# A change to a kernel

A Trainium2 kernel in raw Bass. Each change is traced through the code before it is run; then its result is given, and at the end why.

## The inputs

From the reference program:

~~~python
D_MODEL = 1024
BATCH = 1
SEQ = 512
DEPTH = 2
HEAD_DIM = 64
N_EVEN = (DEPTH + 1) // 2
N_ODD = DEPTH // 2
NORM_EPS = 1e-6
D_FF = ((8 * D_MODEL // 3 + 255) // 256) * 256
POOL_WINDOWS = (2, 4, 8, 16)
POOL_GROUPS = len(POOL_WINDOWS)
POOL_WIDTH = D_MODEL // 4
POOL_GC = POOL_WIDTH // POOL_GROUPS
ATTN_Q_HEADS = (3 * D_MODEL // 4) // HEAD_DIM
ATTN_KV_HEADS = ATTN_Q_HEADS // 3
GQA_GROUP = ATTN_Q_HEADS // ATTN_KV_HEADS
WINDOW = 128
ATTN_BLOCK = 128
ROPE_THETA = 10000.0
EVEN_IN = POOL_WIDTH + (ATTN_Q_HEADS + 2 * ATTN_KV_HEADS) * HEAD_DIM
EVEN_MIX = POOL_WIDTH + ATTN_Q_HEADS * HEAD_DIM
CONV_CH = D_MODEL // 2
CONV_K = 31
SSM_INNER = D_MODEL
SSM_HEAD_DIM = 64
SSM_HEADS = SSM_INNER // SSM_HEAD_DIM
SSM_GROUPS = 4
SSM_STATE = 128
SSM_CONV = 4
SSM_CHUNK = 128
SSM_XBC = SSM_INNER + 2 * SSM_GROUPS * SSM_STATE
ODD_IN = 2 * CONV_CH + SSM_INNER + SSM_XBC + 2 * SSM_HEADS
ODD_MIX = CONV_CH + SSM_INNER
GRID_W = 64
Q_BLOCK = 128
EPS = 1e-6
def setup_inputs(seed=0):
    out = dict(first_inputs(seed))
    for name, value in second_inputs(seed + 1).items():
        if name != "x":
            out[name + "_2"] = value
    return out
def setup_inputs(seed=0):
    import zlib
    import numpy as np
    out = dict(_drawn_inputs(seed))
    spreads = {}
    factors = {'ev_sink': 8.0,
     'cv_ln_b': 4.383,
     'ssm_conv_b': 2.782,
     'q_norm_g_2': 7.412,
     'k_norm_g_2': 7.501,
     'q_a_norm_g_2': 5.779}
    for name, (base, spread) in spreads.items():
        noise = np.random.default_rng([zlib.crc32(name.encode()), seed]).standard_normal(out[name].shape)
        drawn = base * np.exp(spread * noise) if base else spread * noise
        out[name] = jnp.asarray(drawn.astype(out[name].dtype))
    for name, factor in factors.items():
        out[name] = (out[name] * factor).astype(out[name].dtype)
    return out
~~~

## The kernel

This version passes the check below. Parts that the changes do not touch are left out, as marked.

~~~python
from contextlib import ExitStack
import concourse.bass as bass
import numpy as np
from concourse import mybir
P = 128
S = 512
D = 1024
KD = D // P
F = 2816
NF = F // P
EPS = 1e-6
RING = 6
# ... lines 13 to 15 left out
SUMS_B, SPREAD_B = 1, 3
SHORT = ("even", "odd", "mix2")
PIECES = 4
PIECE = 256
OPEN, WHOLE = 3, 2
FIRST = OPEN + WHOLE
SUM_K, FACTOR_K = 0, 4
DOWN = (8, 8, 6)
ACCS = 5
STAT, SPREAD = 5, 6
TURNED, HEADS = 5, (4, 7)
BEHIND = 3
F2 = 4096
NH = F2 // 2 // P
HD = 64
NEG = -1e30
POOL_W, Q_HEADS, KV_HEADS = 256, 12, 4
EVEN_PAIRS = [(0, 3), (1, 4), (2, 5), (6, 9), (7, 10), (8, 11)]
EVEN_ORDER = [("lin", 0), ("lin", 1), ("lin", 2), ("lin", 3), ("lin", 4), ("rot", 2), ("rot", 3)]
for _i in range(5, 10):
    EVEN_ORDER += [("lin", _i)] + ([("grp", (_i - 7) // 2)] if _i in (7, 9) else []) + [("rot", _i - 1)]
EVEN_ORDER += [("val", 0), ("rot", 9), ("val", 1), ("turn", 0), ("turn", 1)]
CONV_K, CONV_T = 31, 4
# ... lines 39 to 44 stand in the diff
RAWS = 5
QK = 96
ALU = mybir.AluOpType
ACT = mybir.ActivationFunctionType
F32 = mybir.dt.float32
F32R = mybir.dt.float32r
class Counts:
    def __init__(self):
        self.blocks = 0
        self.tiles = 0
        self.hidden = 0
        self.sums = 0
        self.squares = 0
        self.norms = 0
        self.xr = 0
        self.xn = 0
        self.units = 0
        self.heads = 0
        self.rounded = 0
        self.marks = {}
    def at(self, name):
        return self.marks.get(name, 0)
    def copy(self):
# ... lines 68 to 82 left out
    def link(self, ins):
        self.eng.wait_ge(self.sem, self.step(ins))
def build(nc, t, stop=99):
    with ExitStack() as ctx:
# ... lines 87 to 108 left out
        g_lo, = over("work", ("g_lo", [P, CONV_T, S], F32R))
        work = sb("work", [P, KD, S])
        sq = work[:, 6:8, :]
        factor = sqsum[:]
        sig, h = work[:, 0:2, :], work[:, 2:4, :]
        pbuf = work[:].rearrange("p (g a) s -> p g a s", a=2)
        raw = work[:, 2:6, :]
# ... lines 116 to 122 left out
        odd_fixed = [("o_tab", [P, 2 + 2 * P], F32), ("o_small", [P, 234], F32), ("o_a", [32, 2], F32),
                     ("o_r", [32, S], F32), ("o_dt", [P, 4, 32], F32), ("o_nr", [P, 4, 32], F32),
# ... lines 125 to 127 left out
        o_tab, o_small, o_a, o_r, o_dt, o_nr, o_mask, identb, o_r3, o_part, o_pick, o_x, o_b, o_c, o_xt, o_z, o_g, o_cv = over(
            "hh", *odd_fixed, ("o_xt", [P, 4, D], F32), ("o_z", [P, KD, S], F32), ("o_g", [P, CONV_T, S], F32),
            ("o_cv", [P, CONV_T, S], F32))
        y_lo, _, z_hi, g_hi = over("hh", *[(n + "_", s, d) for n, s, d in odd_fixed[:-2]], ("y_lo", [P, 2, SG, S], F32R),
                                   ("gap1", [P, 4, D], F32), ("z_hi", [P, KD, S], F32R), ("g_hi", [P, CONV_T, S], F32R))[-4:]
        o_y = over("hh", *[(n + "__", s, d) for n, s, d in odd_fixed], ("gap1_", [P, 4, D], F32), ("o_y", [P, KD, S], F32))[-1]
        o_at, o_bt, o_ct, o_kt = (work[:, 6, q * P:(q + 1) * P] for q in range(4))
        o_ln = work[:, 7, 0:P]
# ... lines 136 to 139 left out
        b_tab, b_small, c_hi, c_lo, b_qk, b_va, b_rot, _, b_qn, b_qr, b_kn, b_kr, b_vb = over(
            "hh", *tab2, *head2, *mid2, ("b_qn", [P, 4, S], F32), ("b_qr", [P, 2, S], F32), ("b_kn", [P, 4, S], F32),
            ("b_kr", [P, S], F32), ("b_vb", [P, 4, S], F32))
        (ya_hi, ya_lo, b_turned, yb_hi, yb_lo, mm_hi, mm_lo) = over(
            "hh", *[(n + "_", s, d) for n, s, d in tab2], ("ya_hi", [P, 4, S], F32R), ("ya_lo", [P, 4, S], F32R),
# ... lines 145 to 157 left out
        blocks_done, acc_drained = sem("blocks_done"), sem("acc_drained")
# ... lines 159 to 177 left out
        a_ready, glu_done, xbc_done, z_done = sem("a_ready"), sem("glu_done"), sem("xbc_done"), sem("z_done")
# ... lines 179 to 181 left out
        dt_arg, dt_exp, dt_log, steps_ready = sem("dt_arg"), sem("dt_exp"), sem("dt_log"), sem("steps_ready")
# ... lines 183 to 199 left out
        def drained(n):
            return ACCS + n + 1
# ... lines 202 to 224 left out
        def idle_pe(pe, to, n):
            for _ in range(n):
# ... lines 227 to 241 left out
        def spread(pe, c, to=SPREAD):
# ... lines 243 to 302 left out
        def tail_square_act(act, c, e, h, y=None):
            if y is not None:
                act.wait_ge(acc_drained, drained(e.tiles - 2 + h))
# ... lines 306 to 318 left out
        def grow_dve(dve, ch, e, gain, y, added, short, low):
# ... lines 320 to 322 left out
            def scaled(i):
                h, k = divmod(i, KD)
# ... lines 325 to 332 left out
            for i in range(2 * KD):
                h, k = divmod(i, KD)
# ... lines 335 to 339 left out
                if i == (5 if short else 6):
                    post_rstd_dve(dve, e, 1)
                    dve.wait_ge(acc_drained, drained(e.tiles - 1))
# ... lines 343 to 346 left out
        def last_dve(dve, e, gain, y, added):
            tail_copy_dve(dve, e, 0, y, added)
            post_rstd_dve(dve, e, 0)
            def scaled(i):
                h, k = divmod(i, KD)
# ... lines 352 to 358 left out
            for i in range(2 * KD):
                h, k = divmod(i, KD)
# ... lines 361 to 368 left out
                if i == 6:
                    post_rstd_dve(dve, e, 1)
                    dve.wait_ge(acc_drained, drained(e.tiles - 1))
                if i == KD - 1:
                    scaled(i + 1)
        def last_pool(pool, e):
            for i in range(0, 2 * KD, 2):
                h, k = divmod(i, KD)
# ... lines 377 to 380 left out
        def pre_dve(dve, ch, e, gain, prev):
# ... lines 382 to 384 left out
            def low(i):
                h, k = divmod(i, KD)
# ... lines 387 to 396 left out
            for k in range(1, KD):
                ins = dve.tensor_tensor(sqsum[:], work[:, 0, :] if k == 1 else sqsum[:], work[:, k, :], ALU.add)
# ... lines 399 to 404 left out
        def pre_act(act, e, gain, first, y=None, short=False):
# ... lines 406 to 412 left out
            for i in range(2 * KD):
                h, k = divmod(i, KD)
# ... lines 415 to 420 left out
                act.activation(work[:, k, half(h)], x[:, k, half(h)], ACT.Square).then_inc(x_squared, 1)
# ... lines 422 to 433 left out
        def pre_pe(pe, e, first, opened):
# ... lines 435 to 442 left out
            def high(i, tiles):
                h, k = divmod(i, KD)
# ... lines 445 to 448 left out
            def low(i, tiles):
                h, k = divmod(i, KD)
# ... lines 451 to 498 left out
        def squares_pool(pool, ch, src, which, ready, done=None):
# ... lines 500 to 532 left out
        def y_act(act, c, m, y):
            act.wait_ge(sum_used, c.sums + m + 1)
            act.wait_ge(acc_drained, drained(c.tiles + m))
# ... lines 536 to 578 left out
        def ffn_act(act, c, e):
            B, T, H = c.blocks, c.tiles, c.hidden
            for n in range(NF):
                for j in (2 * n, 2 * n + 1):
                    round_ahead(act, B + j)
                act.wait_ge(acc_drained, drained(T + 2 * n))
# ... lines 585 to 590 left out
        def ffn_dve(dve, ch, c):
            B, T, H = c.blocks, c.tiles, c.hidden
            for n in range(NF):
# ... lines 594 to 601 left out
                dve.wait_ge(acc_drained, drained(T + 2 * n + 1))
# ... lines 603 to 614 left out
        def stream_sp(sp, g, arr, n, at=None, then=None):
# ... lines 616 to 752 left out
        def attend_act(act, c, units, turned):
            n = len(units)
            for s in range(n + BEHIND + 2):
# ... lines 756 to 762 left out
                if s < n:
# ... lines 764 to 768 left out
                    if u["nsink"] is not None:
                        act.activation(r[:, 6:8], r[:, 6:8], ACT.Exp)
                    for side in range(2):
                        scale = u["scale"] if u["col"] is None else stat[:, 0, u["col"] + side:u["col"] + side + 1]
                        ins = act.activation(pbuf[:, g % 4, side, 0:u["keys"]], scores[g % 2][:, side, 0:u["keys"]], ACT.Exp,
# ... lines 774 to 809 left out
        e_vt = work[:, 0:2, :]
# ... lines 811 to 827 left out
        def even_pe(pe, c, e):
            k = Counts()
            k.blocks = c.blocks + FIRST
            for n, (kind, i) in list(enumerate(EVEN_ORDER))[FIRST:]:
                tile = c.tiles + n
                out = bank[tile % ACCS][:]
                if kind in ("lin", "val"):
                    project(pe, k, tile, [xs_of(xh, xl, KD)])
                elif kind == "turn":
                    pe.wait_ge(acc_drained, acc_free(tile))
                    pe.wait_ge(acc_drained, drained(c.tiles + EVEN_ORDER.index(("val", i))))
# ... lines 839 to 851 left out
            pe.wait_ge(acc_drained, drained(c.tiles + len(EVEN_ORDER) - 1))
# ... lines 853 to 874 left out
        def even_act(act, c):
            g = c.blocks
            for n, (kind, i) in enumerate(EVEN_ORDER):
                if kind in ("lin", "val"):
# ... lines 879 to 881 left out
                if kind == "lin" and i >= 2:
                    act.wait_ge(blocks_done, block_done(g - 1))
                    act.activation(raw[:, i % 4, :], bank[(c.tiles + n) % ACCS][:], ACT.Copy).then_inc(raw_copied, 1)
                if kind == "grp":
                    act.wait_ge(acc_drained, drained(c.tiles + n))
# ... lines 887 to 891 left out
        def even_dve(dve, ch, c):
# ... lines 893 to 902 left out
            def pools(i):
                dve.wait_ge(acc_drained, drained(c.tiles + 1))
# ... lines 905 to 915 left out
            for n, (kind, i) in enumerate(EVEN_ORDER):
                src = bank[(c.tiles + n) % ACCS][:]
                if kind == "lin" and i < 2:
# ... lines 919 to 924 left out
                elif kind == "lin":
# ... lines 926 to 929 left out
                elif kind == "rot":
# ... lines 931 to 935 left out
                    dve.wait_ge(acc_drained, drained(c.tiles + n))
                    dve.tensor_tensor(e_qk[:, i - 2, :], e_qk[:, i - 2, :], tmp[:, i % 2, :], ALU.add)\
                       .then_inc(rotated, 1)
                elif kind == "grp":
                    side += 1
                    dve.wait_ge(side_done, side)
                    dve.wait_ge(rotated, sum(k == "rot" for k, _ in EVEN_ORDER[:n]))
                    dve.tensor_scalar(tmp[:, i, :], src, e_small[:, i:i + 1], None, ALU.mult).then_inc(acc_drained, 1)
                    dve.wait_ge(pool_rounded, i + 1)
                    dve.tensor_tensor(m_lo[:, i, :], tmp[:, i, :], m_hi[:, i, :].bitcast(F32), ALU.subtract)\
                       .then_inc(pool_split, 1)
                    dve.wait_ge(pool_split, i + 1)
                elif kind == "turn":
                    side += 1
                    dve.wait_ge(side_done, side)
                    dve.tensor_copy(e_v[:, i, :], src).then_inc(acc_drained, 1)
                else:
                    dve.wait_ge(blocks_done, block_done(c.blocks + 10 + i))
                    dve.tensor_tensor(e_vt[:, i, :], src, factor, ALU.mult).then_inc(acc_drained, 1)
                    if i == 0:
                        constants()
            dve.wait_ge(acc_drained, drained(c.tiles + len(EVEN_ORDER) - 1))
            dve.wait_ge(rotated, 8)
            attend_dve(dve, ch, c, even_units(), even_turned)
            k = c.copy()
            k.tiles += len(EVEN_ORDER)
            out_dve(dve, ch, k, 1, c.blocks + 12, y)
        SIGN, BACK, MASK_F, MASK_B = 0, 1, 2, 2 + P
# ... lines 964 to 977 stand in the diff
                sp.wait_ge(blocks_done, block_done(c.blocks - 1))
                sp.dma_start(o_tab[:], t["tab_odd"]).then_inc(odd_loaded, 16)
                sp.dma_start(o_small[:], t["od_small"]).then_inc(odd_loaded, 16)
            stream_sp(sp, c.blocks, t["od_in"], ODD_LINS, RING - 1, tables)
            g = c.blocks + ODD_LINS
            for m in range(KD):
                for b, nk in enumerate((8, 4)):
                    load(sp, g + 2 * m + b, t["od_out"][m][:, b * 1024:b * 1024 + nk * P])
        def odd_pool(pool, c):
            g = c.blocks + ODD_LINS
            loaded = CONV_AT + AHEAD + 1
            stream_pool(pool, c.blocks, loaded)
            pool.wait_ge(g_made, 1)
            ch, series = Chain(pool, conv_tap), Chain(pool, series_step)
            ch.link(conv(pool, 3, TAPS[0], o_cv[:, 3, :]))
            for q, j in enumerate(TAPS[1:]):
                d = j - CONV_K // 2
                a, b = max(0, -d), min(S, S - d)
                pool.wait_ge(conv_product, q + 1)
                ch.link(pool.tensor_tensor(o_cv[:, 3, a:b], o_cv[:, 3, a:b], o_product[:, q % 2, a + d:b + d], ALU.add))
# ... lines 998 to 1015 stand in the diff
            pool.wait_ge(acc_drained, drained(c.tiles + len(ORDER_ODD) - 1))
            for i in range(1, CONV_T):
                pool.wait_ge(conv_copied, min(i + 1, CONV_T - 1))
                if i > 1:
                    pool.wait_ge(conv_added, i - 1)
                pool.tensor_tensor(o_sum, o_cv[:, 0, :] if i == 1 else o_sum, o_cv[:, i, :], ALU.add).then_inc(conv_added, 1)
            stream_pool(pool, g, RING)
            pool.wait_ge(norm_copied, 1)
            for i in range(CONV_T):
                pool.tensor_tensor(o_cv[:, i, :], o_cv[:, i, :], tmp[:, 0, :], ALU.subtract).then_inc(centered, 1)
            squares_pool(pool, ch, o_cv, range(CONV_T), lambda i: (centered, i + 1), conv_squared)
            pool.wait_ge(squares_summed, c.squares + 1)
            squares_pool(pool, ch, o_x, range(4), lambda j: (gated, j + 1))
            pool.wait_ge(norm_copied, 2)
            for i in range(CONV_T):
                pool.tensor_tensor(o_cv[:, i, :], o_cv[:, i, :], tmp[:, 1, :], ALU.mult).then_inc(normed, 1)
            squares_pool(pool, ch, o_x, range(4, KD), lambda j: (gated, j + 1), y_summed)
            stream_pool(pool, g + RING, 2 * KD - RING)
        TAPS = [CONV_K // 2] + [j for j in range(CONV_K) if j != CONV_K // 2]
        def tap_weight(i, j):
            return o_small[:, CW + i * CONV_K + j:CW + i * CONV_K + j + 1]
        def conv(eng, i, j, out):
            d = j - CONV_K // 2
            w = tap_weight(i, j)
            if d == 0:
                return eng.tensor_scalar(out, o_g[:, i, :], w, o_small[:, CB_ + i:CB_ + i + 1], ALU.mult, ALU.add)
            a, b = max(0, -d), min(S, S - d)
            return eng.scalar_tensor_tensor(out=out[:, a:b], in0=o_g[:, i, a + d:b + d], scalar=w,
                                            in1=out[:, a:b], op0=ALU.mult, op1=ALU.add)
        def odd_end(c):
            c.blocks += ODD_LINS + 2 * KD
            c.tiles += len(ORDER_ODD)
# ... lines 1048 to 1058 left out
        def odd_pe(pe, c, e):
            k = c.copy()
            k.blocks += FIRST
            rows = work[0:32, 2, :]
            for at, (kind, n) in enumerate(ORDER_ODD):
                tile = c.tiles + at
                out = bank[tile % ACCS]
                if kind == "lin":
# ... lines 1067 to 1070 left out
                if kind == "turn":
                    half, q = divmod(n, 4)
                    pe.wait_ge(xbc_done, 4 * half + 4)
# ... lines 1074 to 1077 left out
                pe.wait_ge(*{"ta": (dt_arg, 1), "tb": (steps_ready, 1), "tc": (steps_ready, 2)}[kind])
                for q in range(4):
                    tok = slice(q * P, (q + 1) * P)
                    if kind == "tb":
                        mm = pe.matmul(out[0:32, tok], o_dt[:, q, :], ident[:], start=True, stop=True)
                    else:
                        mm = pe.transpose(out[:, q * 32:(q + 1) * 32], rows[:, tok] if kind == "ta" else o_r[:, tok], ident[0:32, 0:32])
                mm.then_inc(side_done, 1)
            T = c.tiles + len(ORDER_ODD)
            cb, outs, decays = scan_banks(T)
            pe.wait_ge(acc_drained, drained(T - 2))
# ... lines 1089 to 1091 left out
            def group(u):
                grp, st = divmod(u, 4)
# ... lines 1094 to 1098 left out
            def scan(p, half):
                head, st = units[2 * p]
                out, wide = bank[outs[head // 2 % 2]], S - st * P
                if half == 0:
# ... lines 1103 to 1105 left out
                    if p == 1:
                        pe.wait_ge(acc_drained, drained(T - 1))
# ... lines 1108 to 1116 left out
            for s in range(n + LAG):
# ... lines 1118 to 1121 left out
                u, late = divmod(s + 1, 4)
# ... lines 1123 to 1135 left out
                if s < n:
# ... lines 1137 to 1144 left out
                    for d, (lo, hi, mask) in enumerate(((st * P, S, o_mask[:, 0, :]), (0, (st + 1) * P, o_mask[:, 1, :]))):
                        row = d * SH + head
# ... lines 1147 to 1152 left out
                if s >= LAG:
                    scan(*divmod(s - LAG, 2))
# ... lines 1155 to 1157 left out
            def y_part(j, m):
                b, at = divmod(CONV_T + j, 8)
# ... lines 1160 to 1182 left out
            pe.wait_ge(w_rest, B + 6)
            for q in range(CONV_T + KD):
                if q >= CONV_T:
                    pe.wait_ge(xl_ready, c.xn + q - CONV_T + 1)
                b, at = divmod(q, 8)
                mm = three(pe, bank[(T + 2) % ACCS][:], (B + 4 + b) % RING, at, hi[q], lo[q], q == 0, q == CONV_T + KD - 1)
            mm.then_inc(blocks_done, 2)
            k.blocks, k.tiles = B + 6, T + 3
            out_pe(pe, k, e, [(hi[0:8], lo[0:8]), (hi[8:], lo[8:])], 3)
        def odd_act(act, c):
            act.wait_ge(odd_loaded, 32)
            act.activation(o_a[:, 0:1], o_small[0:32, ALOG:ALOG + 1], ACT.Exp).then_inc(a_ready, 1)
            B, T = c.blocks, c.tiles
            def product(q):
                if q >= 2:
                    act.wait_ge(conv_tap, q)
                act.activation(o_product[:, q % 2, :], o_g[:, 3, :], ACT.Copy, scale=tap_weight(3, TAPS[q + 1]))\
                   .then_inc(conv_product, 1)
            for at, (kind, n) in enumerate(ORDER_ODD):
                if kind == "turn":
                    half, q = divmod(n, 4)
                    act.wait_ge(turns_done, n + 1)
                    act.activation(o_xt[:, q, half * S:(half + 1) * S], bank[(T + at) % ACCS][:], ACT.Copy).then_inc(x_turned, 1)
# ... lines 1206 to 1213 stand in the diff
                if n:
                    round_ahead(act, B + n)
                if n >= CONV_AT:
                    if n == CONV_AT:
# ... lines 1218 to 1229 stand in the diff
                elif n > 2 * CONV_T + 16:
                    i = n - 2 * CONV_T - 17
                    if i == KD - 1:
# ... lines 1233 to 1242 stand in the diff
            y_k.squares += 1
            y_k.add("std", 1)
            decays = scan_banks(T + len(ORDER_ODD))[2]
            def round_y(j):
                act.wait_ge(gated, j + 1)
                act.activation(z_hi[:, j, :], o_x[:, j, :], ACT.Copy, scale=o_small[:, NG + j:NG + j + 1]).then_inc(y_rounded, 1)
            def gate_g(i):
                act.wait_ge(normed, CONV_T)
                if i >= 2:
                    act.wait_ge(g_split, i - 1)
                act.activation(tmp[:, i % 2, :], o_cv[:, i, :], ACT.Silu, bias=o_small[:, LB + i:LB + i + 1],
                               scale=o_small[:, LG + i:LG + i + 1]).then_inc(g_silu, 1)
                act.wait_ge(g_silu, i + 1)
                act.activation(g_hi[:, i, :], tmp[:, i % 2, :], ACT.Copy).then_inc(g_rounded, 1)
            act.activation(red[:, 0, 11:12], meancol[:, 0:1], ACT.Exp)
            for i in range(CONV_T - 1):
                act.wait_ge(conv_made, i + 1)
                act.activation(o_cv[:, i, :], bank[DWC + i][:], ACT.Copy).then_inc(conv_copied, 1)
            round_ahead(act, B + LAST)
            for s, (head, st) in enumerate(ssm_units()):
                act.wait_ge(decays_spread, s + 1)
                if s >= WEIGHTS:
                    act.wait_ge(scanned, s - WEIGHTS + 1)
                wide = S - st * P
                e = o_e[:, s % WEIGHTS, :]
                act.activation(e[:, 0:wide], bank[decays[s % 2][0]][:, st * P:S], ACT.Exp, bias=o_nr[:, st, head:head + 1])
                act.activation(e[:, wide:640], bank[decays[s % 2][1]][:, 0:(st + 1) * P], ACT.Exp,
                               bias=o_nr[:, st, SH + head:SH + head + 1]).then_inc(exps_ready, 1)
# ... lines 1271 to 1275 left out
            act.wait_ge(acc_drained, drained(T + len(ORDER_ODD) - 1))
# ... lines 1277 to 1287 left out
            k.tiles = T + len(ORDER_ODD)
            out_act(act, k, 2, B + LAST, o_y, 1)
        def odd_dve(dve, ch, c):
            B, T = c.blocks, c.tiles
            dve.wait_ge(odd_loaded, 32)
            ch.link(dve.tensor_copy(o_mask[:, 0, :], o_tab[:, MASK_F:MASK_F + P]))
            ch.link(dve.tensor_copy(o_mask[:, 1, :], o_tab[:, MASK_B:MASK_B + P]))
            ch.link(dve.tensor_copy(identb[:], ident[:]))
            dve.wait_ge(a_ready, 1)
            ch.link(dve.tensor_scalar(o_a[:, 1:2], o_a[:, 0:1], -1.0, None, ALU.mult))
            for q in range(3):
                ch.link(dve.tensor_copy(o_pick[32 * q:32 * (q + 1), :], ident[0:32, 0:32]))
            taps = [(i, j) for j in TAPS for i in (0, 1)] + [(2, j) for j in TAPS]
            last = {}
            def tap():
                if not taps:
                    return
                i, j = taps.pop(0)
                if i in last:
                    dve.wait_ge(dve_step, last[i])
                ins = conv(dve, i, j, bank[DWC + i][:])
                if j == TAPS[-1]:
                    ins.then_inc(conv_made, 1)
                else:
                    last[i] = ch.step(ins)
            A, Bq, C, Dq = (work[0:32, q, :] for q in (2, 3, 4, 5))
            side = c.at("side")
# ... lines 1315 to 1320 stand in the diff
                if kind == "ta":
                    dve.wait_ge(side_done, side + 1)
                    dve.tensor_copy(o_at, src[:, 0:P]).then_inc(acc_drained, 1)
                    dve.wait_ge(acc_drained, drained(T + at))
                    dve.scalar_tensor_tensor(out=o_bt, in0=o_at, scalar=-1.0, in1=o_at, op0=ALU.mult, op1=ALU.min).then_inc(dt_arg, 1)
                    continue
                if kind == "tb":
                    dve.wait_ge(side_done, side + 2)
                    dve.tensor_scalar(Bq, src[0:32, :], o_a[:, 1:2], None, ALU.mult).then_inc(acc_drained, 1)
                    ch.link(dve.memset(Dq, 1.0))
                    dve.wait_ge(acc_drained, drained(T + at))
                    ch.link(dve.tensor_tensor_scan(C, Dq, Bq, 0.0, ALU.mult, ALU.add))
                    ch.link(dve.tensor_scalar(Bq, Bq, o_tab[0:32, BACK:BACK + 1], None, ALU.mult))
                    dve.scalar_tensor_tensor(out=o_r[:], in0=C, scalar=o_tab[0:32, SIGN:SIGN + 1], in1=Bq,
                                             op0=ALU.mult, op1=ALU.add).then_inc(steps_ready, 1)
                    dve.wait_ge(steps_ready, 2)
                    ch.link(dve.tensor_copy(o_r3[0:32, :], o_r[:]))
                    ch.link(dve.tensor_tensor(Bq, o_r[:], o_r3[0:32, :], ALU.subtract))
                    ch.link(dve.tensor_copy(o_part[:], Bq))
                    ch.link(dve.tensor_copy(o_r3[32:64, :], o_part[:]))
                    dve.tensor_tensor(o_r3[64:96, :], Bq, o_part[:], ALU.subtract).then_inc(parts_ready, 1)
                    continue
                if kind == "tc":
                    dve.wait_ge(side_done, side + 3)
                    dve.wait_ge(dt_log, 1)
# ... lines 1346 to 1356 stand in the diff
                            ch.link(ins)
                        else:
                            ins.then_inc(g_made, 1)
# ... lines 1360 to 1367 stand in the diff
                    o = src
                    def w(j):
                        return o_small[:, SW + i * SSM_K + j:SW + i * SSM_K + j + 1]
                    src = work[:, 2 + i % 2, :]
                    dve.tensor_tensor(src, o[:], factor, ALU.mult).then_inc(xbc_drained, 1)
                    tap()
                    dve.wait_ge(xbc_drained, i + 1)
                    dve.wait_ge(xbc_begun, i + 1)
                    for j, (a, b, d) in ((0, (2, S, -2)), (1, (1, S, -1)), (3, (0, S - 1, 1))):
                        if j:
                            tap()
                            dve.wait_ge(dve_step, at)
                        ins = dve.scalar_tensor_tensor(out=o[:, a:b], in0=src[:, a + d:b + d], scalar=w(j), in1=o[:, a:b],
                                                       op0=ALU.mult, op1=ALU.add)
                        if j < 3:
# ... lines 1383 to 1400 stand in the diff
            while taps:
                tap()
            k = c.copy()
            T2 = T + len(ORDER_ODD)
            cb, outs, _ = scan_banks(T2)
            units = ssm_units()
            n = len(units)
            def gate_y(j):
                if j in (0, KD - 1):
                    dve.wait_ge(z_done, KD - 1 if j == 0 else KD)
                dve.wait_ge(scanned, 16 * (j // 2) + 14 + 2 * (j % 2))
                dve.scalar_tensor_tensor(out=o_x[:, j, :], in0=o_x[:, j, :], scalar=o_small[:, DS + j:DS + j + 1],
                                         in1=bank[outs[j % 2]][:], op0=ALU.mult, op1=ALU.add).then_inc(pair_read, 1)
                dve.wait_ge(pair_read, j + 1)
                dve.tensor_tensor(o_x[:, j, :], o_x[:, j, :], o_z[:, j, :], ALU.mult).then_inc(gated, 1)
            def split_y(j):
                dve.wait_ge(y_rounded, j + 1)
                dve.scalar_tensor_tensor(out=y_lo[:, j % 2, j // 2, :], in0=o_x[:, j, :], scalar=o_small[:, NG + j:NG + j + 1],
                                         in1=z_hi[:, j, :].bitcast(F32), op0=ALU.mult, op1=ALU.subtract).then_inc(y_split, 1)
            for s in range(1, n + LAG + 2, 2):
                if s == 4 * MEAN_K - 1:
                    dve.wait_ge(mean_ready, 1)
                    dve.tensor_copy(tmp[:, 0, :], bank[cb[MEAN_K % 2]][:]).then_inc(norm_copied, 1)
# ... lines 1424 to 1469 left out
        COS_A, SIN_A, COS_B, SIN_B, ROT_A, ROT_B = 0, S, 2 * S, 3 * S, 4 * S, 4 * S + P
# ... lines 1471 to 1477 left out
        ORDER2 += [("upr", 0), ("rot", 3), ("upr", 1), ("turn", 0), ("upn", 0), ("rotup", 0), ("upn", 1), ("rotup", 1)]
# ... lines 1479 to 1538 left out
        def b_sq(q):
            return work[:, 3 + q % 5, :]
        b_vt = work[:, 1, :]
# ... lines 1542 to 1548 left out
        def mix2_pe(pe, c, e):
# ... lines 1550 to 1570 left out
            for kind, i in ORDER2:
# ... lines 1572 to 1581 left out
                elif kind == "turn":
                    pe.wait_ge(acc_drained, acc_free(tile))
                    pe.wait_ge(acc_drained, drained(c.tiles + TILES2.index(("va", 0))))
# ... lines 1585 to 1599 left out
                elif kind in ("rot", "rotkr", "rotup"):
                    src, made = rotated_tile(kind, i)
                    turn = b_rot[:] if kind == "rot" and i < 4 else b_tab[:, ROT_A:ROT_A + P] if kind == "rot" else \
                        b_tab[:, ROT_B:ROT_B + P]
                    pe.wait_ge(acc_drained, acc_free(tile))
                    pe.wait_ge(acc_drained, drained(c.tiles + TILES2.index(made)))
                    pe.wait_ge(tables_loaded, 48 + 32 * (c.at("tables") + 1))
                    pe.matmul(out, turn, src, start=True, stop=True).then_inc(side_done, 1)
                elif kind in ("upr", "upn"):
                    u = UPS2.index((kind, i))
# ... lines 1610 to 1632 left out
            pe.wait_ge(acc_drained, drained(c.tiles + len(TILES2) - 1))
# ... lines 1634 to 1649 left out
            def gate():
# ... lines 1651 to 1654 left out
            attend_pe(pe, k, units, mix2_turned, {len(units) + BEHIND: gate} if late else
                      {len(units) + BEHIND - 1: gate, len(units) + BEHIND: gate}, {2: lambda: values(0), 3: lambda: values(2)})
            for m in range(KD):
                for _ in range(2 if m else 1 if late else 0):
                    gate()
# ... lines 1660 to 1687 left out
        def mix2_act(act, c, layer):
# ... lines 1689 to 1691 left out
            for kind, i in ORDER2:
# ... lines 1693 to 1698 left out
                if (kind, i) in LINS2 or (kind in ("upr", "upn") and UPS2.index((kind, i)) % 2 == 0) or (kind, i) == ("kn", 0):
                    round_ahead(act, g + (1 if g < c.blocks + OPEN else 0))
                    g += 1
                if kind in ("qk", "cq", "kv"):
                    q = NORMS2.index((kind, i))
                    act.wait_ge(acc_drained, drained(T + n))
                    if q >= 5:
                        act.wait_ge(squares_summed, c.squares + max(q - 5 - KR, KV) + 1)
                    dst = b_qk[:, i, :] if kind == "qk" else c_raw[:, i if kind == "cq" else QR + i, :]
                    act.activation(b_sq(q), dst, ACT.Square).then_inc(x_squared, 1)
                elif kind == "spread" and i >= RAWS:
                    for q in range(QR if i == RAWS else KR):
                        j = q if i == RAWS else QR + q
                        if q == (QR if i == RAWS else KR) - 1:
                            act.wait_ge(acc_drained, drained(T + n))
# ... lines 1714 to 1722 left out
            for m in range(KD):
                for q in range(2):
                    round_ahead(act, g)
                    g += 1
                    act.wait_ge(acc_drained, drained(T + 4 * m + q))
                    act.activation(work[:, q, :], work[:, q, :], ACT.Sigmoid,
# ... lines 1729 to 1732 left out
                act.activation(mm_hi[:, m, :], work[:, 2, :], ACT.Copy).then_inc(merged_rounded, 1)
            k.tiles = T + 4 * KD
            out_act(act, k, 1, g, y)
        def mix2_dve(dve, ch, c):
# ... lines 1737 to 1741 left out
            for kind, i in ORDER2:
# ... lines 1743 to 1750 left out
                if kind == "sum":
                    if i in ROOTS2:
                        dve.wait_ge(std_ready, c.at("std") + 1 + list(ROOTS2).index(i))
# ... lines 1754 to 1776 left out
                elif kind == "turn":
# ... lines 1778 to 1800 left out
                elif kind in ("rot", "rotkr", "rotup"):
                    side, rots = side + 1, rots + 1
                    dst, _ = rotated_tile(kind, i)
# ... lines 1804 to 1806 left out
                    dve.tensor_tensor(work[:, 0, :], src[:], b_tab[:, sin:sin + S], ALU.mult).then_inc(acc_drained, 1)
                    if kind == "rot" and i < 4:
                        dve.wait_ge(x_squared, c.at("sq") + NORMS2.index(("qk", i)) + 1)
                        ch.link(dve.scalar_tensor_tensor(out=dst, in0=dst, scalar=b_small[:, 0:1],
                                                         in1=b_tab[:, COS_A:COS_A + S], op0=ALU.mult, op1=ALU.mult))
                    else:
                        ch.link(dve.tensor_tensor(dst, dst, b_tab[:, cos:cos + S], ALU.mult))
                    dve.tensor_tensor(dst, dst, work[:, 0, :], ALU.add).then_inc(rotated, 1)
                elif kind in ("upr", "upn"):
                    u = UPS2.index((kind, i))
# ... lines 1817 to 1836 left out
            for m in range(KD):
                for q in range(2):
                    dve.wait_ge(blocks_done, block_done(g + 3 * m + q))
                    dve.tensor_tensor(work[:, q, :], bank[(T + 4 * m + q) % ACCS][:], factor, ALU.mult).then_inc(acc_drained, 1)
# ... lines 1841 to 1844 left out
                dve.tensor_tensor(work[:, 2, :], work[:, 0, :], bank[(T + 4 * m + 2) % ACCS][:], ALU.mult).then_inc(acc_drained, 1)
                dve.tensor_tensor(work[:, 3, :], work[:, 1, :], bank[(T + 4 * m + 3) % ACCS][:], ALU.mult).then_inc(acc_drained, 1)
                dve.wait_ge(acc_drained, drained(T + 4 * m + 3))
                dve.tensor_tensor(work[:, 2, :], work[:, 2, :], work[:, 3, :], ALU.add).then_inc(merged, 1)
                dve.wait_ge(merged_rounded, G + m + 1)
                dve.tensor_tensor(mm_lo[:, m, :], work[:, 2, :], mm_hi[:, m, :].bitcast(F32), ALU.subtract)\
# ... lines 1851 to 1880 left out
        def ffn2_act(act, c, e):
            B, T, H = c.blocks, c.tiles, c.hidden
            for part in range(2):
                for j in range(NH):
                    round_ahead(act, B + j)
                    act.wait_ge(acc_drained, drained(T + j))
# ... lines 1887 to 1929 left out
        for kind, _ in PHASES:
# ... lines 1931 to 1943 left out
        def _(sp):
# ... lines 1945 to 1959 left out
            for i in range(2 * KD):
                h, k = divmod(i, KD)
# ... lines 1962 to 1965 left out
        def _(pool):
# ... lines 1967 to 1971 left out
            for n, (kind, i) in enumerate(PHASES):
# ... lines 1973 to 1981 left out
                elif n == 0:
# ... lines 1983 to 1985 left out
                    pool.sem_inc(w_rest, 1)
# ... lines 1987 to 1992 left out
        def _(pe):
# ... lines 1994 to 2015 left out
        def _(act):
            c = Counts()
            for i in range(PIECES):
                h, q = divmod(i, PIECES // 2)
# ... lines 2020 to 2044 left out
        def _(dve):
            c = Counts()
            ch = Chain(dve, dve_step)
            dve.sem_inc(acc_drained, ACCS)
            dve.sem_inc(hl_done, 2)
            dve.sem_inc(sum_used, 2)
            for n, width in enumerate((D, CONV_T * P, QR * P, KR * P)):
# ... lines 2052 to 2079 left out
def tiles_of(w):
    K, N = w.shape
    return np.ascontiguousarray(w.reshape(K // P, P, N // P, P).transpose(2, 1, 0, 3).reshape(N // P, P, K))
def columns(v):
    return v.reshape(-1, P).T
def even_table():
    f = np.float32
# ... lines 2087 to 2089 left out
    mask = np.concatenate([np.where(j >= q, 0, NEG), np.zeros((P, P)), np.where(j <= q, 0, NEG)], 1)
    s = np.arange(S)
    inv_count = np.stack([1.0 / (np.clip(s + w - w // 2, 0, S) - np.clip(s - w // 2, 0, S)) for w in (2, 4, 8, 16)])
    pool = np.concatenate([np.repeat(inv_count[0:2], HD, 0), np.repeat(inv_count[2:4], HD, 0)], 1)
    return np.concatenate([np.cos(ang), np.sin(ang), mask, pool, rotation(P, HD)], 1).astype(f)
def rotation(n, width, first=0):
    r = np.zeros((n, n), np.float32)
# ... lines 2097 to 2100 left out
def second_table():
    f = np.float32
    row, col = np.repeat(np.arange(S // 64), 64).astype(f), np.tile(np.arange(64), S // 64).astype(f)
    def angles(dim):
# ... lines 2105 to 2107 left out
        return np.concatenate([r, r, c, c], 1).T.astype(f)
    a, b = np.tile(angles(HD), (2, 1)), angles(32)
    b = np.tile(b, (4, 1))
    return np.concatenate([np.cos(a), np.sin(a), np.cos(b), np.sin(b), rotation(P, 32), rotation(P, 16)], 1).astype(f)
def lay_out(a):
    r = {}
    r["x"] = np.ascontiguousarray(a["x"][0].T.reshape(KD, P, S).transpose(1, 0, 2))
    gate, up, down = a["ffn_w_gate"], a["ffn_w_up"], a["ffn_w_down"]
    r["ffn_up"] = np.stack([np.stack([tiles_of(gate[l, i]), tiles_of(up[l, i])], 1).reshape(2 * NF, P, D)
                            for l in range(2) for i in range(2)])
    r["ffn_down"] = np.stack([tiles_of(down[l, i]) for l in range(2) for i in range(2)])
    g = [a["norm_w"].reshape(12, D)] + [a[n][l:l + 1] for l in range(2)
                                        for n in ("pre_mix_g_2", "post_mix_g_2", "pre_ffn_g_2", "post_ffn_g_2")]
    r["gains"] = np.ascontiguousarray(np.concatenate(g).reshape(20, KD, P).transpose(2, 0, 1))
    w = a["ev_w_in"][0]
    qw, kw = Q_HEADS * HD, KV_HEADS * HD
    q0, k0, v0 = POOL_W, POOL_W + qw, POOL_W + qw + kw
    q_cols = np.concatenate([np.arange(HD) + HD * head for pair in EVEN_PAIRS for head in pair])
    r["ev_in"] = tiles_of(np.concatenate([w[:, :q0], w[:, k0:v0], w[:, q0 + q_cols], w[:, v0:]], 1))
    w = a["ev_w_out"][0]
    r["ev_out"] = tiles_of(np.concatenate([w[:POOL_W], w[POOL_W + q_cols]]))
    wg = np.zeros((P, 2, P), np.float32)
    for g in range(4):
        half = slice(g % 2 * HD, g % 2 * HD + HD)
        wg[half, g // 2, half] = a["ev_pool_w"][0, g]
    r["ev_wg"] = wg
    r["ev_small"] = np.ascontiguousarray(np.concatenate(
        [columns(a["ev_pool_scale"][0]), np.broadcast_to(a["ev_sink"][0][np.array(EVEN_PAIRS).reshape(-1)], (P, Q_HEADS))], 1))
    r["tab_even"] = even_table()
    w = a["od_w_in"][0]
# ... lines 2138 to 2145 stand in the diff
    steps[:2 * SH, 1] = a["ssm_A_log"][0].reshape(-1)
    r["od_small"] = np.ascontiguousarray(np.concatenate([
        a["cv_dw_w"][0].reshape(CONV_K, CONV_T, P).transpose(2, 1, 0).reshape(P, -1), columns(a["cv_dw_b"][0]),
        columns(a["cv_ln_g"][0]), columns(a["cv_ln_b"][0]),
        a["ssm_conv_w"][0].reshape(SSM_K, 16, P).transpose(2, 1, 0).reshape(P, -1), columns(a["ssm_conv_b"][0]),
        columns(np.repeat(a["ssm_D"][0], HD)), columns(a["ssm_norm_w"][0]), steps], 1))
    s, l = np.arange(P)[:, None], np.arange(P)[None]
    back = (np.arange(P) >= SH)[:, None]
    r["tab_odd"] = np.concatenate([np.where(back, -1, 1), back, np.where(l >= s, 0, NEG), np.where(l <= s, 0, NEG)],
                                  1).astype(np.float32)
    a_cols = np.concatenate([np.arange(HD) + HD * head for j in range(4) for head in (j, j + 4)])
    ins, ups, kvs, gates, outs, smalls, fup, fdown = ([] for _ in range(8))
    for i in range(2):
        w = a["w_in_2"][i]
        kr = np.tile(w[:, 1408:1440], (1, 4))
        ins.append(tiles_of(np.concatenate([w[:, 768:1408], w[:, 512:640], w[:, a_cols], kr, w[:, 640:768]], 1)))
        up = a["w_q_up_2"][i].reshape(QR * P, 8, QK)
        nope, rope = np.split(tiles_of(np.concatenate([up[:, :, :HD].reshape(QR * P, -1), up[:, :, HD:].reshape(QR * P, -1)], 1)), [4])
        ups.append(np.concatenate([rope, nope]).transpose(1, 0, 2).reshape(P, -1))
        kv = a["w_kv_up_2"][i].reshape(KR * P, 8, 2, HD)
        kn, vb = (np.ascontiguousarray(kv[:, :, j]).reshape(KR * P, 8 * HD) for j in range(2))
        kvs.append(np.stack([tiles_of(kn).transpose(1, 0, 2).reshape(P, -1), vb.reshape(KR, P, 8 * HD).transpose(1, 0, 2).reshape(P, -1)]))
        ga, gb = tiles_of(w[:, 1440:1440 + D]), tiles_of(w[:, 1440 + D:])
        br = np.concatenate([tiles_of(a["w_branch_a_2"][i][a_cols]), tiles_of(a["w_branch_b_2"][i])], 2)
        gates.append(np.stack([ga, gb, br], 1).reshape(3 * KD, P, D))
        outs.append(tiles_of(a["w_o_2"][i]))
        smalls.append(np.concatenate([np.tile(a["q_norm_g_2"][i], 2)[:, None], np.tile(a["k_norm_g_2"][i], 2)[:, None],
                                      columns(a["q_a_norm_g_2"][i]), columns(a["kv_a_norm_g_2"][i]),
                                      np.zeros((P, 1), np.float32), columns(a["b_gate_2"][i])], 1))
        fup.append(tiles_of(a["w_ffn_up_2"][i]).reshape(2, NH, P, D))
        fdown.append(np.stack([tiles_of(part).reshape(KD, P, 2, D).transpose(0, 2, 1, 3).reshape(2 * KD, P, D)
# ... lines 2177 to 2182 left out
def kernel(**inputs):
# ... lines 2184 to 2191 left out
    return np.ascontiguousarray(got.results[0]["out_x"].transpose(1, 0, 2).reshape(D, S).T)[None]
~~~

## The check

Each version is built for the chip and then run in the instruction-level simulator with its race detector on. The run must end, and the outputs must be finite and agree with the reference within bounds. A version can fail by a data race, a semaphore race, a deadlock, NaN or inf, wrong values, a read of memory that it has not written, or a refusal by the build. The simulator fills memory that was never written with NaN and refuses most reads of bytes that still belong to an earlier tile.

## Change 1, to the kernel above

~~~diff
--- before.py
+++ after.py
@@ -39,6 +39,7 @@
 SSM_K = 4
 SH, SG, SN = 16, 4, 128
 ODD_LINS = 2 * CONV_T + 16 + 1 + 8
+STEPS_AT = 6
 LOG_TERMS = 7
 WEIGHTS, LAG = 10, 6
 QR, KR = 3, 2
@@ -964,14 +965,18 @@
         CW, CB_, LG, LB, SW, SB, DS, NG, DTB, ALOG = 0, 124, 128, 132, 136, 200, 216, 224, 232, 233
         LAST = 2 * CONV_T + 25
         MEAN_K, VAR_AT, SPREAD_K = 3, 36, 11
-        ORDER_ODD = [("lin", n) for n in range(2 * CONV_T + 17)]
+        GLUS = [n for n in range(2 * CONV_T + 1) if n != STEPS_AT]
+        XBCS = range(2 * CONV_T + 1, 2 * CONV_T + 17)
+        ORDER_ODD = []
+        for _n in range(2 * CONV_T + 17):
+            ORDER_ODD += [("lin", _n)] + ([("ta", 0)] if _n == STEPS_AT + 1 else [])
         for _q in range(8):
-            ORDER_ODD += [("turn", _q), ("lin", 2 * CONV_T + 17 + _q)] + ([("ta", 0)] if _q == 0 else [])
-            if _q in (4, 6):
-                ORDER_ODD += [("tb" if _q == 4 else "tc", 0)]
+            ORDER_ODD += [("turn", _q), ("lin", 2 * CONV_T + 17 + _q)]
+            if _q in (1, 3):
+                ORDER_ODD += [("tb" if _q == 1 else "tc", 0)]
         CONV_AT = 2 * CONV_T + 1
         TWICE = LAST - 6
-        SERIES_AT = 2 * CONV_T + 19 - CONV_AT + 2
+        SERIES_AT = 2
         DWC = 5
         def odd_sp(sp, c):
             def tables():
@@ -998,18 +1003,21 @@
                 if loaded < ODD_LINS:
                     rest_block(pool, c.blocks + loaded)
                     loaded += 1
+                r = LOG_TERMS - (q - SERIES_AT)
                 if q == SERIES_AT:
                     pool.wait_ge(dt_inverted, 1)
                     series.link(pool.tensor_tensor(o_bt, o_bt, o_ct, ALU.mult))
                     series.link(pool.tensor_tensor(o_ct, o_bt, o_bt, ALU.mult))
                     series.link(pool.tensor_scalar(o_kt, o_ct, 1.0 / (2 * LOG_TERMS + 1), None, ALU.mult))
-                    for r in range(LOG_TERMS - 1, 0, -1):
-                        series.link(pool.tensor_scalar(o_kt, o_kt, 1.0 / (2 * r + 1), None, ALU.add))
-                        series.link(pool.tensor_tensor(o_kt, o_kt, o_ct, ALU.mult))
+                elif 1 <= r < LOG_TERMS:
+                    series.link(pool.tensor_scalar(o_kt, o_kt, 1.0 / (2 * r + 1), None, ALU.add))
+                    series.link(pool.tensor_tensor(o_kt, o_kt, o_ct, ALU.mult))
+                elif r == 0:
                     series.link(pool.tensor_scalar(o_kt, o_kt, 1.0, 2.0, ALU.add, ALU.mult))
                     series.link(pool.tensor_tensor(o_kt, o_kt, o_bt, ALU.mult))
+                elif r == -1:
+                    steps = o_dt[:].rearrange("p a b -> p (a b)")
                     series.link(pool.tensor_scalar(o_at, o_at, 0.0, None, ALU.max))
-                    steps = o_dt[:].rearrange("p a b -> p (a b)")
                     series.link(pool.tensor_tensor(steps, o_kt, o_at, ALU.add))
                     pool.tensor_scalar(o_at, steps, 1e-38, None, ALU.max).then_inc(steps_ready, 1)
             stream_pool(pool, c.blocks + loaded, ODD_LINS - loaded)
@@ -1206,8 +1214,8 @@
                 if kind != "lin":
                     continue
                 tile = bank[(T + at) % ACCS][:]
-                i = n - 2 * CONV_T
-                if 0 <= i < 16:
+                i = n - XBCS[0]
+                if n in XBCS:
                     act.wait_ge(xbc_drained, i + 1)
                     act.activation(tile, work[:, 2 + i % 2, :], ACT.Identity, bias=o_small[:, SB + i:SB + i + 1],
                                    scale=o_small[:, SW + i * SSM_K + 2:SW + i * SSM_K + 3]).then_inc(xbc_begun, 1)
@@ -1218,12 +1226,14 @@
                         act.wait_ge(g_made, 1)
                     for q in range(2 if n >= TWICE else 1):
                         product(n - CONV_AT + max(0, n - TWICE) + q)
-                if n < 2 * CONV_T and n % 2 == 1:
-                    i = n // 2
-                    act.wait_ge(acc_drained, drained(T + n))
+                if n in GLUS and GLUS.index(n) % 2 == 1:
+                    i = GLUS.index(n) // 2
+                    act.wait_ge(acc_drained, drained(T + at))
                     act.activation(work[:, i % 2, :], work[:, i % 2, :], ACT.Sigmoid).then_inc(glu_done, 1)
-                elif 2 * CONV_T <= n < 2 * CONV_T + 16:
-                    i = n - 2 * CONV_T
+                elif n in XBCS:
+                    if n == XBCS[0]:
+                        act.wait_ge(dt_arg, 2)
+                        act.activation(o_bt, o_bt, ACT.Exp).then_inc(dt_exp, 1)
                     dst = (o_x[:, i, :] if i < 8 else o_b[:, i - 8, :] if i < 12 else o_c[:, i - 12, :])
                     act.wait_ge(xbc_convolved, i + 1)
                     act.activation(dst, tile, ACT.Silu).then_inc(xbc_done, 1)
@@ -1233,10 +1243,7 @@
                         continue
                     act.wait_ge(acc_drained, drained(T + at))
                     act.activation(o_z[:, i, :], o_z[:, i, :], ACT.Silu).then_inc(z_done, 1)
-                    if i == 1:
-                        act.wait_ge(dt_arg, 2)
-                        act.activation(o_bt, o_bt, ACT.Exp).then_inc(dt_exp, 1)
-                    elif i == 4:
+                    if i == 0:
                         act.wait_ge(steps_ready, 1)
                         act.activation(o_ln, o_at, ACT.Ln).then_inc(dt_log, 1)
             k, y_k = c.copy(), c.copy()
@@ -1315,6 +1322,10 @@
             for at, (kind, n) in enumerate(ORDER_ODD):
                 src = bank[(T + at) % ACCS]
                 if kind == "turn":
+                    if n == 0:
+                        for i in (15, 16):
+                            dve.wait_ge(xbc_done, i)
+                            dve.sem_inc(acc_drained, 1)
                     dve.wait_ge(x_turned, n + 1)
                     dve.sem_inc(acc_drained, 1)
                     continue
@@ -1346,11 +1357,11 @@
                     dve.tensor_tensor(o_nr[:].rearrange("p a b -> p (a b)"), o_ln, src[:, 0:P], ALU.subtract).then_inc(acc_drained, 1)
                     continue
                 dve.wait_ge(blocks_done, block_done(B + n))
-                if n < 2 * CONV_T:
-                    i = n // 2
-                    dst = work[:, i % 2, :] if n % 2 else o_g[:, i, :]
+                if n in GLUS:
+                    i, gate = divmod(GLUS.index(n), 2)
+                    dst = work[:, i % 2, :] if gate else o_g[:, i, :]
                     dve.tensor_tensor(dst, src[:], factor, ALU.mult).then_inc(acc_drained, 1)
-                    if n % 2:
+                    if gate:
                         dve.wait_ge(glu_done, i + 1)
                         ins = dve.tensor_tensor(o_g[:, i, :], o_g[:, i, :], work[:, i % 2, :], ALU.mult)
                         if i < CONV_T - 1:
@@ -1360,8 +1371,8 @@
                     for _ in range(3 if n >= 4 else 0):
                         tap()
                     continue
-                if n < 2 * CONV_T + 16:
-                    i = n - 2 * CONV_T
+                if n in XBCS:
+                    i = n - XBCS[0]
                     if i >= 2:
                         dve.wait_ge(xbc_done, i - 1)
                         dve.sem_inc(acc_drained, 1)
@@ -1383,18 +1394,16 @@
                             at = ch.step(ins)
                         else:
                             ins.then_inc(xbc_convolved, 1)
-                elif n == 2 * CONV_T + 16:
-                    dve.wait_ge(xbc_done, 16)
-                    dve.sem_inc(acc_drained, 2)
+                elif n == STEPS_AT:
                     dve.tensor_tensor(A, src[0:32, :], factor[0:32, :], ALU.mult).then_inc(acc_drained, 1)
                     dve.wait_ge(acc_drained, drained(T + at))
                     dve.tensor_scalar(A, A, o_small[0:32, DTB:DTB + 1], None, ALU.add).then_inc(dt_arg, 1)
                 else:
                     i = n - 2 * CONV_T - 17
                     dve.tensor_tensor(o_z[:, i, :], src[:], factor, ALU.mult).then_inc(acc_drained, 1)
-                    for _ in range((6, 6, 5, 6, 2, 5, 7, 8)[i]):
+                    for _ in range((6, 2, 6, 6, 6, 6, 6, 7)[i]):
                         tap()
-                if n == 2 * CONV_T + 19:
+                if n == XBCS[1]:
                     dve.wait_ge(dt_exp, 1)
                     ch.link(dve.tensor_scalar(o_ct, o_bt, 2.0, None, ALU.add))
                     dve.reciprocal(o_ct, o_ct).then_inc(dt_inverted, 1)
@@ -2138,8 +2147,8 @@
     cc = CONV_T * P
     pairs = np.concatenate([np.arange(P) + P * i + cc * j for i in range(CONV_T) for j in range(2)])
     z0, x0, d0 = 2 * cc, 2 * cc + D, 2 * cc + D + D + 2 * SG * SN
-    r["od_in"] = tiles_of(np.concatenate([w[:, pairs], w[:, x0:d0], w[:, d0:], np.zeros((D, P - 2 * SH), np.float32),
-                                          w[:, z0:x0]], 1))
+    r["od_in"] = tiles_of(np.concatenate([w[:, pairs[:STEPS_AT * P]], w[:, d0:], np.zeros((D, P - 2 * SH), np.float32),
+                                          w[:, pairs[STEPS_AT * P:]], w[:, x0:d0], w[:, z0:x0]], 1))
     r["od_out"] = tiles_of(a["od_w_out"][0])
     steps = np.zeros((P, 2), np.float32)
     steps[:2 * SH, 0] = a["ssm_dt_bias"][0].reshape(-1)
~~~

### Trace

1. Diff, hunk by hunk.
- `STEPS_AT = 6`: new constant.
- Order: `GLUS`=[0..5,7,8], `XBCS`=9..24, `ORDER_ODD` gets "ta" after lin 7, "tb" after lin 26, "tc" after lin 28; `SERIES_AT` becomes 2.
- Pool: the series over `o_bt/o_ct/o_kt/o_at/o_dt` is spread over taps; `dt_inverted`, `steps_ready`.
- ACT: xbc index, glu gate test, Exp of `o_bt` moved to lin 9, Ln moved to lin 25; `dt_arg`, `dt_exp`, `dt_log`.
- DVE: two `acc_drained` increments move to turn 0; glu, xbc and dt branches renumbered; tap counts; reciprocal moved to lin 10.
- Host: `od_in` columns reordered.

2. Positions. Lins 0..7 sit at 0..7, ta at 8, lins 8..24 at 9..25, turn 0 at 26, lin 25 at 27, turn 1 at 28, lin 26 at 29, tb at 30, turn 2 at 31, lin 27 at 32, turn 3 at 33, lin 28 at 34, tc at 35, turn 4 at 36, lin 29 at 37, turn 5 at 38, lin 30 at 39, turn 6 at 40, lin 31 at 41, turn 7 at 42, lin 32 at 43. The length is 44, as before (25+16+3). The first five entries remain glu lins, so the early tiles are unaffected.

3. Host columns. `pairs[:768]` gives tiles 0..5; `w[:, d0:]` is 32 columns plus 96 zeros, tile 6; the remaining 256 pair columns are tiles 7 and 8; then x at 9..24 and z at 25..32. This agrees with `GLUS`, `STEPS_AT` and `XBCS`.

4. Glu branch. `divmod(GLUS.index(n), 2)`: n=0 gives (0,0), n=5 gives (2,1), n=7 gives (3,0), n=8 gives (3,1). ACT's gates are n=1,3,5,8 and wait `drained(T + at)`, for n=8 at=9. `g_made` now comes at n=8, and ACT first waits for it at n=9, after its own sigmoid. Values match.

5. Does dt at lin 6 overwrite live scratch? `A` is `work[0:32,2]`; PE's ta reads it after `dt_arg` 1; DVE's ta waits `side_done, side + 1`, and only later does xbc 0 write `work[:,2]`. The read has finished by then. Tb's `Bq`, `C`, `Dq` come after `xbc_done` 16 at turn 0, so xbc 15's use of `work[:,3]` is over.

6. Exp and reciprocal. ACT at n=9 waits `dt_arg` 2, given by DVE's ta at position 8, before any xbc work. DVE at n=10 waits `dt_exp` 1. Pool at q=2 needs `conv_product` 3 (ACT n=11) and `dt_inverted` (DVE n=10). ACT's product(3) at n=12 waits `conv_tap` 3, which Pool reaches before the series at q=2. No cycle.

7. Series trips: q=2 gives r=7 and the first three operations; q=3..8 give r=6..1; q=9 gives r=0; q=10 gives r=-1. The old polynomial is reproduced in the same order. `steps_ready` 1 needs product(10), issued at ACT n=19; ACT's Ln at n=25 and PE's tb at 30 come later. Closed.

8. Taps. 93 in all: glu lins 4,5,7,8 take 12, sixteen xbc tiles take 48, leaving 33; the new counts sum to 45, and `if not taps: return` absorbs the excess. Rows i=0,1 are finished at n=3, before the first tap at n=4.

9. Moved drains. At xbc i≥2 DVE increments for xbc i-2, so after xbc 15 the tiles at 24 and 25 are owed. Turn 0 pays them before waiting `x_turned`. If lin 26 (at 29) waits, in the usual form, for tile 24, the payment needs only `xbc_done` 15, so PE is not stuck. PE's exact accumulator wait for lins and turns lies in left-out lines; `acc_free(tile)` appears for other phases.

10. Now the increments of `acc_drained` themselves: is each bare `dve.sem_inc(acc_drained, 1)` ordered after the previous engine increment? The Trainium skill's PSUM page says a sequencer-only increment waits only for dispatch of earlier instructions, not their completion. So each turn needs another chain.
- Turns 1, 3, 5, 6, 7 follow a lin drain of `o_z`. ACT waits `drained(T + at)` for that lin before it issues the turn's copy, and `x_turned` follows: ordered.
- Turn 2 follows tb, whose branch has `dve.wait_ge(acc_drained, drained(T + at))`: ordered.
- Turn 4 follows tc: `dve.tensor_tensor(o_nr..., src[:, 0:P], ...).then_inc(acc_drained, 1)` then `continue`. No wait follows it.

11. Does `x_turned` 5 imply that tc's subtract has ended? ACT's turn 4 waits `turns_done` 5 and has earlier waited `drained(T+34)`, not 35. PE's turn 4 follows PE's tc transposes, but not DVE's read of them. Nothing printed links them. DVE can therefore dispatch the subtract, find `x_turned` at 5, and fire turn 4's increment while the subtract still reads the bank.

12. Is there a wait exactly on that count? Tile 40, turn 6, reuses tile 35's bank (40-35 = 5 = `ACCS`). A free-bank wait for it is `drained(T+35)`, which the increments through 34 plus either tc's or turn 4's can meet. In the old order tc was at 41, followed only by turn 7 (42) and lin 32 (43); the following printed PE wait is `drained(T - 2)`, tile 42, needing both increments. The old order thus never exposed the ambiguous value; the new place, with nine more tiles before the scan, does. The later `drained(T+37)` of ACT's lin 29 needs all three and is sound.

13. Remaining places. `steps_ready` 1 (Pool) and 2 (DVE) are ordered through PE's tb and `side_done`. `at` is overwritten inside the xbc loop by `ch.step(ins)`, but the added `n == XBCS[1]` block does not use it. New operands are legal: Pool touches SBUF only.

14. Weighing. Values, scratch and cycles all closed. The open fault is tc's missing wait: its engine increment and turn 4's sequencer increment can both satisfy the wait that frees tile 35's bank. The likely first report is a semaphore race on `acc_drained`; a bank overwrite by turn 6 would be its consequence. The doubt is the left-out form of PE's wait, and whether the detector treats `sem_inc` as following DVE completions. Forecast: a failure by semaphore race, with moderate confidence.

Verdict before the run: it fails with a semaphore race (chance of passing: 45 in 100).

### Result

The version failed with a semaphore race.

~~~text
SemaphoreRace: PE (I-12442) waits for semaphore $116 acc_drained >= 233, which can be met by DVE (I-29875) (incremented it to 233) and also by DVE (I-29875) (incremented it to 233), DVE (I-29877) (incremented it to 234), DVE (I-29879) (incremented it to 235): on hardware the wait may pass after either.
~~~

## Trying a fix

Steps 10 to 12 found it: I-29875 is likely tc's subtract (to 233), I-29877 turn 4's bare `sem_inc` (234), I-29879 lin 29's drain (235). PE's I-12442 is likely turn 6's wait for tile 35's bank. Tc's branch lacks `drained(T + at)` before `continue`.

~~~diff
--- before.py
+++ after.py
@@ -1356,4 +1356,5 @@
                     dve.wait_ge(dt_log, 1)
                     dve.tensor_tensor(o_nr[:].rearrange("p a b -> p (a b)"), o_ln, src[:, 0:P], ALU.subtract).then_inc(acc_drained, 1)
+                    dve.wait_ge(acc_drained, drained(T + at))
                     continue
                 dve.wait_ge(blocks_done, block_done(B + n))
~~~

Turn 4's increment now comes after the subtract's own, so 233 has one meaning and 234 follows it. All earlier increments are DVE's and stand before the wait, so it cannot deadlock, and no count changes. Turn 2 is already covered by tb's wait, the other turns by ACT's waits. The remaining risk is a second fault in the moved drains or the spread series, or a left-out wait. Chance of passing: 82 in 100.

The patched version passed the check.

The run confirms that the added wait closes the reported race and hides no second fault that this check finds; the patched version was not run on a chip. The patch cures the fault. Turn 4's increment now follows completion of the subtract, and all of the change stays. DVE gives up dispatching past the subtract before it ends. That PE's wait is turn 6's rests on left-out lines, as the try says.

## Why change 1 failed

The deciding rule is the one step 10 takes from the Trainium skill's PSUM page: a sequencer-only increment waits only for dispatch of earlier instructions. `x_turned` 5 does not follow the subtract either. Before the change, `drained(T - 2)` needed the increments of both "tc" and turn 7, so their order did not matter to it.

On a chip PE could write the bank while DVE still reads it, a PSUM collision (not run).

The trace in hindsight. The forecast was right, and steps 10 to 12 decided it. Step 12 is false in "nine more tiles before the scan": tiles 36 to 43 are eight. The message also lists a third increment, 235, likely lin 29's multiply. Step 12's form of PE's wait rested on left-out lines. That the message's 233 is tile 35's count is inferred, because the phase's first tile number is not printed; the passing patch, which adds only a wait for that count, bears it out. The result settles step 14's doubt: the detector does not let a later `sem_inc` stand for completion of the earlier DVE instruction.

To carry over. When a bare `sem_inc` follows an engine instruction that increments the same semaphore, check after each reorder whether a wait falls on the first increment's exact count. If one does, and the waiting engine is not already ordered after the first increment (as by an earlier wait that needs both), the bare increment must be ordered after the first increment or after that wait. A wait on the same engine does this, and so does a chain through another engine, as ACT's waits and `x_turned` do for turns 1, 3, 5, 6 and 7.
